# Rescheduling the vector engine's work in the mixer slots: spectral products and sums, inverse transforms with gating, and the GLA output-norm statistics

A Trainium2 kernel in raw Bass, reviewed for correctness before it was run.

## The reference

~~~python
import math
import jax
import jax.numpy as jnp
from jax import lax
import numpy as np
D_MODEL = 1024
BATCH = 1
SEQ = 256
DEPTH = 2
DEC_BATCH = 1
DEC_SEQ = 256
PAST_LEN = 128
GLA_HEADS = 4
GLA_DK = 64
GLA_DV = 128
GLA_KW = GLA_HEADS * GLA_DK
GLA_WIDTH = GLA_HEADS * GLA_DV
GLA_GATE_RANK = 16
GLA_GATE_TEMP = 16.0
GLA_CHUNK = 64
HY_WIDTH = D_MODEL - GLA_WIDTH
HY_ORDER = 2
HY_DIRS = 2
HY_SHORT = 3
HY_BANDS = 8
HY_EMB = 1 + 2 * HY_BANDS
HY_FFN = 64
HY_N_FILT = HY_ORDER * HY_DIRS * HY_WIDTH
HY_FAST_DECAY = 0.3
HY_SLOW_DECAY = 1.5
HY_DECAY_TARGET = 1e-2
D_FF = -(-8 * D_MODEL // (3 * 256)) * 256
NORM_EPS = 1e-6
IN_SIZES = (GLA_KW, GLA_KW, GLA_WIDTH, GLA_WIDTH, 2 * GLA_GATE_RANK, (HY_ORDER + 1) * HY_WIDTH)
IN_WIDTH = sum(IN_SIZES)
kernel_name = "hybrid_gla_hyena_encoder"
def rmsnorm(x, w):
    xf = x.astype(jnp.float32)
    y = xf * lax.rsqrt(jnp.mean(xf * xf, axis=-1, keepdims=True) + NORM_EPS)
    return (y * w.astype(jnp.float32)).astype(x.dtype)
def gla_chunk_scan(q, k, v, g):
    B, H, T, DK = q.shape
    DV = v.shape[-1]
    C = GLA_CHUNK
    NC = T // C
    def chunks(a):
        return jnp.moveaxis(a.reshape(B, H, NC, C, a.shape[-1]), 2, 0)
    qc, kc, vc, gc = chunks(q), chunks(k), chunks(v), chunks(g)
    bc = jnp.cumsum(gc, axis=-2)
    lower = jnp.tril(jnp.ones((C, C), dtype=bool))[:, :, None]
    def step(S, inp):
        qi, ki, vi, bi = inp
        o_inter = jnp.einsum('bhik,bhkv->bhiv', qi * jnp.exp(bi), S)
        diff = jnp.where(lower, bi[:, :, :, None, :] - bi[:, :, None, :, :], -jnp.inf)
        A = jnp.einsum('bhik,bhjk,bhijk->bhij', qi, ki, jnp.exp(diff))
        o = o_inter + jnp.einsum('bhij,bhjv->bhiv', A, vi)
        b_last = bi[:, :, -1:, :]
        S = jnp.exp(b_last[:, :, 0, :, None]) * S + jnp.einsum(
            'bhjk,bhjv->bhkv', ki * jnp.exp(b_last - bi), vi)
        return S, o
    S0 = jnp.zeros((B, H, DK, DV), jnp.float32)
    _, o = lax.scan(step, S0, (qc, kc, vc, bc))
    return jnp.moveaxis(o, 0, 2).reshape(B, H, T, DV)
def gla_group(q, k, v, r, g_lr, wg_f, bg_f, wg_b, bg_b, norm_w):
    B, T, _ = q.shape
    def heads(a, d):
        return a.reshape(B, T, GLA_HEADS, d).transpose(0, 2, 1, 3).astype(jnp.float32)
    qh = heads(q, GLA_DK) * (GLA_DK ** -0.5)
    kh = heads(k, GLA_DK)
    vh = heads(v, GLA_DV)
    lr_f, lr_b = jnp.split(g_lr, 2, axis=-1)
    def log_gate(z, w, b):
        return jax.nn.log_sigmoid(heads(z @ w + b, GLA_DK)) / GLA_GATE_TEMP
    g_f = log_gate(lr_f, wg_f, bg_f)
    g_b = log_gate(lr_b, wg_b, bg_b)
    rev = lambda a: jnp.flip(a, axis=2)
    o = gla_chunk_scan(qh, kh, vh, g_f) + rev(gla_chunk_scan(rev(qh), rev(kh), rev(vh), rev(g_b)))
    o = rmsnorm(o.transpose(0, 2, 1, 3), norm_w)
    return o.reshape(B, T, GLA_WIDTH).astype(r.dtype) * jax.nn.silu(r)
def short_conv_centred(u, w, b):
    T = u.shape[1]
    up = jnp.pad(u, ((0, 0), (1, 1), (0, 0)))
    return up[:, :T] * w[0] + up[:, 1:T + 1] * w[1] + up[:, 2:] * w[2] + b
def hyena_filters(L, w1, b1, freq1, w2, b2, freq2, w3):
    t = jnp.linspace(0.0, 1.0, L, dtype=jnp.float32)[:, None]
    pos_w = (2.0 * math.pi / L) * jnp.arange(L, dtype=jnp.float32)[:, None]
    bands = jnp.linspace(1e-4, HY_BANDS - 1.0, HY_BANDS, dtype=jnp.float32)
    feats = jnp.concatenate([t, jnp.cos(bands * pos_w), -jnp.sin(bands * pos_w)], axis=-1)
    feats = feats.astype(w1.dtype)
    hid = jnp.sin(freq1 * (feats @ w1 + b1))
    hid = jnp.sin(freq2 * (hid @ w2 + b2))
    filt = (hid @ w3).astype(jnp.float32).reshape(L, HY_ORDER, HY_DIRS, HY_WIDTH)
    max_decay = math.log(HY_DECAY_TARGET) / HY_FAST_DECAY
    min_decay = math.log(HY_DECAY_TARGET) / HY_SLOW_DECAY
    deltas = jnp.abs(jnp.linspace(min_decay, max_decay, HY_WIDTH, dtype=jnp.float32))
    filt = filt * jnp.exp(-t * deltas)[:, None, None, :]
    fwd, bwd = filt[:, :, 0], filt[:, :, 1]
    kern = jnp.concatenate([fwd, jnp.zeros_like(fwd[:1]), jnp.flip(bwd[1:], axis=0)], axis=0)
    return jnp.fft.rfft(kern, axis=0)
def fft_long_conv(u, k_freq, d):
    L = u.shape[1]
    uf = u.astype(jnp.float32)
    y = jnp.fft.irfft(jnp.fft.rfft(uf, n=2 * L, axis=1) * k_freq, n=2 * L, axis=1)[:, :L]
    return (y + uf * d.astype(jnp.float32)).astype(u.dtype)
def hyena_group(u, conv_w, conv_b, w1, b1, freq1, w2, b2, freq2, w3, skip, norm_w):
    u = short_conv_centred(u, conv_w, conv_b)
    v, x1, x2 = jnp.split(u, HY_ORDER + 1, axis=-1)
    k_freq = hyena_filters(u.shape[1], w1, b1, freq1, w2, b2, freq2, w3)
    z = x1 * fft_long_conv(v, k_freq[:, 0], skip[0])
    z = x2 * fft_long_conv(z, k_freq[:, 1], skip[1])
    return rmsnorm(z, norm_w)
def encoder_layer(x, norm_mix, w_in, gla_wg_f, gla_bg_f, gla_wg_b, gla_bg_b, gla_norm,
                  hy_conv_w, hy_conv_b, hy_w1, hy_b1, hy_freq1, hy_w2, hy_b2, hy_freq2, hy_w3,
                  hy_skip, hy_norm, w_out, norm_ffn, w_gate, w_up, w_down):
    h = rmsnorm(x, norm_mix)
    proj = jnp.einsum('btd,de->bte', h, w_in)
    q, k, v, r, g_lr, hy_in = jnp.split(proj, np.cumsum(IN_SIZES)[:-1].tolist(), axis=-1)
    o_gla = gla_group(q, k, v, r, g_lr, gla_wg_f, gla_bg_f, gla_wg_b, gla_bg_b, gla_norm)
    o_hy = hyena_group(hy_in, hy_conv_w, hy_conv_b, hy_w1, hy_b1, hy_freq1, hy_w2, hy_b2,
                       hy_freq2, hy_w3, hy_skip, hy_norm)
    x = x + jnp.einsum('bte,ed->btd', jnp.concatenate([o_gla, o_hy], axis=-1), w_out)
    h = rmsnorm(x, norm_ffn)
    ff = jax.nn.silu(h @ w_gate) * (h @ w_up)
    return x + ff @ w_down
def encoder_trunk(x, weights, norm_final):
    for layer in range(DEPTH):
        x = encoder_layer(x, *[w[layer] for w in weights])
    return rmsnorm(x, norm_final)
def setup_inputs(seed: int = 0) -> dict:
    key = jax.random.key(seed)
    keys = jax.random.split(key, 26)
    def nrm(i, shape, scale):
        return scale * jax.random.normal(keys[i], shape, jnp.float32)
    L = DEPTH
    return {
        'x_prompt': nrm(0, (BATCH, SEQ, D_MODEL), 1.0),
        'x_sample': nrm(1, (DEC_BATCH, DEC_SEQ, D_MODEL), 1.0),
        'norm_mix': 1.0 + nrm(2, (L, D_MODEL), 0.02),
        'w_in': nrm(3, (L, D_MODEL, IN_WIDTH), D_MODEL ** -0.5),
        'gla_wg_f': nrm(4, (L, GLA_GATE_RANK, GLA_KW), GLA_GATE_RANK ** -0.5),
        'gla_bg_f': nrm(5, (L, GLA_KW), 0.1),
        'gla_wg_b': nrm(6, (L, GLA_GATE_RANK, GLA_KW), GLA_GATE_RANK ** -0.5),
        'gla_bg_b': nrm(7, (L, GLA_KW), 0.1),
        'gla_norm': 1.0 + nrm(8, (L, GLA_DV), 0.02),
        'hy_conv_w': nrm(9, (L, HY_SHORT, (HY_ORDER + 1) * HY_WIDTH), 0.5),
        'hy_conv_b': nrm(10, (L, (HY_ORDER + 1) * HY_WIDTH), 0.02),
        'hy_w1': nrm(11, (L, HY_EMB, HY_FFN), HY_EMB ** -0.5),
        'hy_b1': nrm(12, (L, HY_FFN), 0.1),
        'hy_freq1': 1.0 + nrm(13, (L, HY_FFN), 0.02),
        'hy_w2': nrm(14, (L, HY_FFN, HY_FFN), HY_FFN ** -0.5),
        'hy_b2': nrm(15, (L, HY_FFN), 0.1),
        'hy_freq2': 1.0 + nrm(16, (L, HY_FFN), 0.02),
        'hy_w3': nrm(17, (L, HY_FFN, HY_N_FILT), 0.01),
        'hy_skip': nrm(18, (L, HY_ORDER, HY_WIDTH), 0.1),
        'hy_norm': 1.0 + nrm(19, (L, HY_WIDTH), 0.02),
        'w_out': nrm(20, (L, D_MODEL, D_MODEL), D_MODEL ** -0.5),
        'norm_ffn': 1.0 + nrm(21, (L, D_MODEL), 0.02),
        'w_gate': nrm(22, (L, D_MODEL, D_FF), D_MODEL ** -0.5),
        'w_up': nrm(23, (L, D_MODEL, D_FF), D_MODEL ** -0.5),
        'w_down': nrm(24, (L, D_FF, D_MODEL), D_FF ** -0.5),
        'norm_final': 1.0 + nrm(25, (D_MODEL,), 0.02),
    }
def reference(x_prompt, x_sample, norm_mix, w_in, gla_wg_f, gla_bg_f, gla_wg_b, gla_bg_b,
              gla_norm, hy_conv_w, hy_conv_b, hy_w1, hy_b1, hy_freq1, hy_w2, hy_b2, hy_freq2,
              hy_w3, hy_skip, hy_norm, w_out, norm_ffn, w_gate, w_up, w_down, norm_final):
    weights = (norm_mix, w_in, gla_wg_f, gla_bg_f, gla_wg_b, gla_bg_b, gla_norm,
               hy_conv_w, hy_conv_b, hy_w1, hy_b1, hy_freq1, hy_w2, hy_b2, hy_freq2, hy_w3,
               hy_skip, hy_norm, w_out, norm_ffn, w_gate, w_up, w_down)
    y_prompt = encoder_trunk(x_prompt, weights, norm_final)
    y_sample = encoder_trunk(x_sample, weights, norm_final)
    return (y_prompt, y_sample)
_drawn_inputs = setup_inputs
def setup_inputs(seed=0):
    import zlib
    import numpy as np
    out = dict(_drawn_inputs(seed))
    spreads = {}
    factors = {'gla_bg_f': 3.488,
     'gla_bg_b': 3.5,
     'gla_norm': 5.228,
     'hy_freq1': 3.156,
     'hy_freq2': 2.682,
     'hy_norm': 2.991,
     'norm_ffn': 2.913,
     'norm_final': 2.812}
    for name, (base, spread) in spreads.items():
        noise = np.random.default_rng([zlib.crc32(name.encode()), seed]).standard_normal(out[name].shape)
        drawn = base * np.exp(spread * noise) if base else spread * noise
        out[name] = jnp.asarray(drawn.astype(out[name].dtype))
    for name, factor in factors.items():
        out[name] = (out[name] * factor).astype(out[name].dtype)
    return out
~~~

## The kernel before

This version passed the check below.

Parts that the change does not touch are left out, as marked.

~~~python
import math
from contextlib import ExitStack
import numpy as np
import concourse.bass as bass
from concourse import mybir
F32 = mybir.dt.float32
F32R = mybir.dt.float32r
U8 = mybir.dt.uint8
ALU = mybir.AluOpType
ACT = mybir.ActivationFunctionType
P = 128
D_MODEL, SEQ, NSEQ, DEPTH = 1024, 256, 2, 2
TOK = SEQ * NSEQ
HEADS, DK, DV, RANK, TEMP = 4, 64, 128, 16, 16.0
HY, ORDERS = 512, 2
EMB, FFN_HY = 17, 64
D_FF = 2816
EPS = 1e-6
KT = D_MODEL // P
FT = D_FF // P
CT = HY // P
TT = TOK // P
HALF = D_MODEL // 2
U_GLR = 0
U_OUT = 25
U_FFN = U_OUT + KT
U_DOWN = U_FFN + 2 * FT
UNITS = U_DOWN + FT
RING, RAW = 3, 2
KINDS = (("glr", 0), ("q", 0), ("q", 1), ("k", 0), ("k", 1), ("v", 0), ("hv", 0), ("hv", 1), ("hv", 2), ("hv", 3),
         ("v", 1), ("x1", 0), ("x1", 1), ("x1", 2), ("x1", 3), ("v", 2), ("v", 3),
         ("x2", 0), ("x2", 1), ("x2", 2), ("x2", 3), ("r", 0), ("r", 1), ("r", 2), ("r", 3))
BRANCH = {"hv": 0, "x1": CT, "x2": 2 * CT}
EVACS = [sum(k in ("v", "r") for k, _ in KINDS[:t + 1]) for t in range(U_OUT)]
CONVS = [sum(k in BRANCH for k, _ in KINDS[:t + 1]) for t in range(U_OUT)]
GROUP = 3
OUT_BANKS = ((2, 3), (4, 5), (0, 1), (6, 7))
DOWN_BANKS = ((6, 7), (0, 1), (2, 3), (4, 5))
START_BANKS = ((0, 1), (2, 3), (6, 7), (4, 5))
FREE_BANKS = (0, 1, 6, 7)
LEVELS = (128, 64, 32, 16, 8, 4, 2, 1)
MASKED = (16, 8, 4, 2, 1)
BLOCK = 64
NEAR = 2 * MASKED[0]
STEPS = ((0,), (1, 2), (3, 4, 5), (6, 7))
STEP_OF = (0, 1, 1, 2, 2, 2, 3, 3)
PUTS = (0, 0, 0, 6)
FACT = 6
LA, FB = 2, 4
V_AT = {(7, 0): 0, (11, 1): 1, (16, 0): 2, (17, 0): 3}
T_AT = {(10, 0): 0, (12, 0): 1, (16, 1): 2, (19, 1): 3}
D_AT = {(10, 1): 0, (11, 0): 1, (15, 0): 2, (15, 1): 3, (18, 1): 4, (19, 0): 5, (21, 0): 6, (21, 1): 7}
B_AT = {(13, 0): 0, (14, 1): 1, (17, 1): 2, (18, 0): 3, (20, 0): 4, (20, 1): 5, (22, 1): 6, (23, 0): 7}
W3_AT = {(5, 0): (0, 0), (5, 1): (0, 1), (7, 1): (1, 0), (8, 0): (1, 1)}
S_AT = ({(6, 0): (0, 2), (6, 1): (2, 4), (8, 1): (4, 6), (9, 0): (6, 8)},
        {(0, 1): (0, 2), (1, 1): (2, 4), (2, 1): (4, 6), (3, 1): (6, 8)})
C_CW = 0
C_CB = C_CW + 3 * 12
C_GN = C_CB + 12
C_BG = C_GN + 1
C_HN = C_BG + HEADS
C_B1 = C_HN + CT
C_F1 = C_B1 + 1
C_B2 = C_F1 + 1
C_F2 = C_B2 + 1
C_Z = C_F2 + 1
C_MISC = C_Z + HEADS * P
C_W1 = C_MISC
C_W2 = C_W1 + FFN_HY
C_W3 = C_MISC + ORDERS * HY
N_PAR = C_W3 + ORDERS * HY
SKIP_ROW = 64
K_ID = 0
K_FEAT = K_ID + P + P // 2
K_DFT = K_FEAT + SEQ
K_INV = K_DFT + 4 * 2 * P
K_WIN = K_INV + 4 * P
N_CST = K_WIN + 2 * HY
COMPS = 4
F_NET1, F_NET2, F_W3A, F_W3B = 5, 8, 11, 14
def aside(g):
    n = g % UNITS
    if n in (U_FFN, U_FFN + 1):
        return n - U_FFN
    return n if n < 2 and g >= UNITS else None
RINGED = [g for g in range(DEPTH * UNITS) if aside(g) is None]
PLACE = {g: i for i, g in enumerate(RINGED)}
class Signal:
    def __init__(self, sem, per_layer):
        self.sem, self.per_layer = sem, per_layer
    def at(self, L, n):
        return L * self.per_layer + n
class Steps:
    def __init__(self, sem):
        self.sem, self.n = sem, 0
    def next(self):
        self.n += 1
        return self.n
def build(nc, x_d, units_d, par_d, cst_d, mask_d, gain_d, y_d):
    with ExitStack() as ctx:
# ... lines 101 to 109 left out
        def sem(name):
            return ctx.enter_context(nc.semaphore(name))
# ... lines 112 to 126 left out
        ones = sb("ones", P)
        oss = sb("oss", HEADS * TT)
        u_tok = sb("u_tok", 2 * HY, at=xs_at)[:, :].rearrange("p (t c) -> p t c", t=2)
        prod = sb("prod", 2 * HY, at=xs_at + 8 * HY)[:, :].rearrange("p (r c) -> p r c", r=2)
# ... lines 131 to 152 left out
        spec_at = place[0]
        spec = sb("spec", COMPS * HY)[:, :].rearrange("p (f c) -> p f c", f=COMPS)
        assert place[0] <= nc.sbuf_usable_end, (place[0], nc.sbuf_usable_end)
        hid_hi = sb("hid_hi", FT * TOK, F32R, at=mix)[:, :].rearrange("p (f t) -> p f t", f=FT)
        hid_lo = sb("hid_lo", FT * TOK, F32R, at=mix + 4 * FT * TOK)[:, :].rearrange("p (f t) -> p f t", f=FT)
        net_at = u_at + 8 * 4 * TOK
        assert mix + 8 * FT * TOK <= net_at
        ab = [t.rearrange("p (t k) c -> p t k c", t=2) for t in (spec, u[:, 8:12])]
        arg = sb("arg", SEQ, at=net_at)
        turn = sb("turn", SEQ, at=net_at + 4 * SEQ)
# ... lines 163 to 182 left out
        inv = cst[:, K_INV:K_WIN].rearrange("p (f t) -> p f t", f=4)
        even_odd = ((prod[:, 0], prod[:, 1]), (spec[:, 0], spec[:, 1]))
        win = cst[:, K_WIN:N_CST].rearrange("p (t c) -> p t c", t=2)
        ps = ctx.enter_context(nc.psum_tensor("ps", [P, 8, TOK], F32))
# ... lines 187 to 216 left out
        osq = Signal(sem("s_osq"), 4)
        osum = Signal(sem("s_osum"), 4)
        o_ms = Signal(sem("s_o_ms"), 1)
        o_rms = Signal(sem("s_o_rms"), 1)
        o_inv = Signal(sem("s_o_inv"), 1)
        osc = Signal(sem("s_osc"), 4)
        otp = Signal(sem("s_otp"), 4)
# ... lines 224 to 290 left out
        def _(sp):
# ... lines 292 to 300 left out
            for L in range(DEPTH):
                for n in range(UNITS):
                    load_unit(L * UNITS + n)
                    if L == 0 and n == 0:
                        sp.dma_start(par[:, :], par_d[0]).then_inc(s_par, 16)
                    if L == 0 and n == 1:
                        sp.dma_start(mask_f, mask_d).then_inc(s_mask, 16)
                        sp.dma_start(cst[:, K_DFT:N_CST], cst_d[:, K_DFT:N_CST]).then_inc(s_dft, 16)
                    if n == U_OUT - 3:
                        sp.wait_ge(xsd.sem, xsd.at(2 * L + 1, 0))
                        sp.wait_ge(abp.sem, abp.at(L, 8))
                        sp.dma_start(gain[:, :], gain_d[2 * L + 1]).then_inc(s_gain, 16)
                    if n == U_FFN + 4 and L + 1 < DEPTH:
                        sp.wait_ge(normed.sem, normed.at(L, 8))
                        sp.dma_start(par[:, :], par_d[L + 1]).then_inc(s_par, 16)
# ... lines 316 to 325 left out
        def _(act):
# ... lines 327 to 359 left out
            def norm(b, nxt):
# ... lines 361 to 368 left out
                x_round(b, 0)
                if not b:
                    hi_unit(nxt)
                x_square(b, 2)
# ... lines 373 to 377 left out
                x_round(b, 3)
                if not b:
                    hi_unit(nxt + 1)
            def round_tile(L, n):
# ... lines 382 to 496 left out
            for L in range(DEPTH):
                for slot in range(U_OUT):
                    if L == 0 and (slot - 1, 1) in S_AT[L]:
                        filter_copy(L, *S_AT[L][slot - 1, 1])
                    factors(L, slot, False)
                    hi_unit(L * UNITS + slot + 2)
                    factors(L, slot, True)
                    if L == 0 and slot == 1:
                        sine_of(L, 0, hid1, FFN_HY)
                    if (slot - 1, 1) in V_AT:
# ... lines 507 to 517 left out
                    if slot == 21:
                        act.wait_ge(o_ms.sem, o_ms.at(L, 1))
                        nc.scalar.activation(oss[:, :], oss[:, :], ACT.Sqrt).then_inc(o_rms.sem, 1)
                    if slot == 22:
                        act.wait_ge(o_inv.sem, o_inv.at(L, 1))
                        for h in range(HEADS):
                            for n in range(TT):
                                k = TT * h + n
                                last = nc.scalar.activation(v_tok[:, h, n], v_tok[:, h, n], ACT.Copy, scale=oss[:, k:k + 1])
                            last.then_inc(osc.sem, 1)
                        hyena_square(L, 0)
# ... lines 529 to 538 left out
                    if slot in (2, 3):
                        shift_sums(L, slot - 2)
                    if L == 0 and slot == 3:
                        sine_of(L, 1, hid_a, P)
                    if slot in (6, 7):
                        shift_sums(L, slot - 4)
                    if L == 0 and (slot, 0) in S_AT[L]:
                        filter_copy(L, *S_AT[L][slot, 0])
                    for h in range(HEADS):
                        if slot == 4 * h + 8:
                            near_copy(L, h)
                    evacuate(L, slot)
                    if L and (slot, 1) in S_AT[L]:
                        filter_copy(L, *S_AT[L][slot, 1])
                round_tile(L, 2)
# ... lines 554 to 592 left out
        def _(pool):
# ... lines 594 to 606 left out
            def exponents(L, slot):
                hp = step_at(slot - 3)
                if not hp:
                    return
                h, p = hp
# ... lines 612 to 652 left out
        def _(v):
            def x_add(b, tt):
                for n in range(2):
                    if n == 0:
                        v.wait_ge(outp.sem, outp.at(b - 1, tt + 1))
                    nc.vector.tensor_tensor(x[:, tt, half(n)], x[:, tt, half(n)], ps[:, norm_banks(b)[tt][n], :],
                                            ALU.add).then_inc(xres.sem, 1)
            def x_mean(b, tt):
                v.wait_ge(xsq.sem, xsq.at(b, 2 * tt + 1))
                nc.vector.tensor_scalar(rs[:, TT + tt:TT + tt + 1], ss[:, 2 * tt:2 * tt + 1], 1.0 / D_MODEL, EPS,
                                        ALU.mult, ALU.add).then_inc(xpre.sem, 1)
            def x_gain(b, tt):
                if tt == 0:
# ... lines 666 to 668 left out
                for n in range(2):
                    if b == 0:
                        v.wait_ge(s_x[tt], 16)
                    else:
                        v.wait_ge(xres.sem, xres.at(b - 1, 2 * tt + n + 1))
                    nc.vector.tensor_tensor(xs[:, tt % 2, half(n)], x[:, tt, half(n)], gain[:, half(n)], ALU.mult)\
                        .then_inc(xsd.sem, 1)
            def x_diagonal(b, tt):
                v.wait_ge(xrt.sem, xrt.at(b, tt + 1))
                a = dve.next()
                nc.vector.reciprocal(rs[:, tt:tt + 1], rs[:, tt:tt + 1]).then_inc(dve.sem, 1)
                v.wait_ge(dve.sem, a)
                nc.vector.tensor_scalar(diag[:, tt % 2], ident, rs[:, tt:tt + 1], None, ALU.mult).then_inc(xdg.sem, 1)
            def x_scale(b, tt):
                v.wait_ge(xrt.sem, xrt.at(b, tt + 1))
                a = dve.next()
                nc.vector.reciprocal(rs[:, tt:tt + 1], rs[:, tt:tt + 1]).then_inc(dve.sem, 1)
                if tt == 0:
                    v.wait_ge(s_gain, 16 * (b + 1))
                v.wait_ge(dve.sem, a)
                for n in range(2):
                    nc.vector.scalar_tensor_tensor(out=x[:, tt, half(n)], in0=x[:, tt, half(n)],
                                                   scalar=rs[:, tt:tt + 1], in1=gain[:, half(n)], op0=ALU.mult,
                                                   op1=ALU.mult).then_inc(xsd.sem, 1)
            def x_rest(b, tt, n):
                v.wait_ge(xhi.sem, xhi.at(b, 2 * tt + n + 1))
# ... lines 695 to 720 left out
            def reduce_turn(L, n, rows, bank, b, f):
# ... lines 722 to 727 left out
                nc.vector.tensor_scalar(t, ps[0:rows, bank, 0:SEQ], par[0:rows, b:b + 1], par[0:rows, f:f + 1],
                                        ALU.add, ALU.mult).then_inc(dve.sem, 1)
                v.wait_ge(dve.sem, a)
                magic = 1.5 * 2.0 ** 23
                a = dve.next()
                nc.vector.tensor_scalar(k, t, 1.0 / (2 * math.pi), magic, ALU.mult, ALU.add).then_inc(dve.sem, 1)
                v.wait_ge(dve.sem, a)
                a = dve.next()
                nc.vector.tensor_scalar(k, k, -magic, None, ALU.add).then_inc(dve.sem, 1)
                v.wait_ge(dve.sem, a)
                for c in TURN_PARTS:
                    a = dve.next()
                    nc.vector.scalar_tensor_tensor(out=t, in0=k, scalar=-c, in1=t, op0=ALU.mult,
                                                   op1=ALU.add).then_inc(dve.sem, 1)
                    v.wait_ge(dve.sem, a)
                nc.vector.tensor_scalar(t, t, PI_BELOW, -PI_BELOW, ALU.min, ALU.max).then_inc(turned.sem, 1)
            def hidden_pair(L):
                v.wait_ge(sine.sem, sine.at(L, 2))
                nc.vector.tensor_copy(hid_b[0:FFN_HY, :], hid_a[0:FFN_HY, :])
                a = dve.next()
                nc.vector.tensor_scalar(hid_b[FFN_HY:P, :], hid_a[FFN_HY:P, :], -1.0, None, ALU.mult)\
                    .then_inc(dve.sem, 1)
                v.wait_ge(dve.sem, a)
                nc.vector.memset(hid_a[FFN_HY:P, 0:1], 0.0).then_inc(hidab.sem, 1)
            def window(L, o, t):
                for k in range(2):
                    n = 2 * t + k
                    v.wait_ge(abp.sem, abp.at(L, 4 * o + n + 1))
                    nc.vector.tensor_tensor(ab[o][:, t, k], ps[:, w3_bank(L, n), :], win[:, t], ALU.mult)\
                        .then_inc(abw.sem, 1)
            def gate_parts(L):
                for h in range(HEADS):
                    v.wait_ge(zabs.sem, zabs.at(L, h + 1))
                    nc.vector.tensor_scalar(zneg[:, h], ps[:, 2 + h, :], par[:, C_BG + h:C_BG + h + 1], 0.0,
                                            ALU.add, ALU.min).then_inc(zmin.sem, 1)
                nc.vector.memset(bt.rearrange("p h (s t) -> p (h s) t", s=NSEQ)[DK:P, :, 0:1], 0.0)
            def evacuate(L, t):
# ... lines 765 to 768 left out
                for n in range(2):
                    h = 2 * i + n
                    rows = slice(DK * n, DK * n + DK)
                    nc.vector.tensor_scalar(fwd[0:DK, h], b[rows], scale, None, ALU.mult)
                    last = nc.vector.tensor_scalar(bwd[DK:P, h], b[rows], scale, None, ALU.mult)
                last.then_inc(qk.sem, 1)
            def gate_sums(L, h):
                v.wait_ge(zln.sem, zln.at(L, h + 1))
                v.wait_ge(zmin.sem, zmin.at(L, h + 1))
                for s in range(NSEQ):
                    cols = slice(SEQ * s, SEQ * s + SEQ)
                    last = nc.vector.tensor_tensor_scan(cum[:, h, cols], zneg[:, h, cols], zlog[:, h, cols],
                                                        0.0, ALU.add, ALU.subtract)
                last.then_inc(scan.sem, 1)
            def scaled(L, slot):
                hp = step_at(slot - 4)
                if not hp:
                    return
                h, p = hp
                if p == 0:
                    v.wait_ge(qk.sem, qk.at(L, 3 + h // 2))
                for l in STEPS[p]:
                    s, n = LEVELS[l], lvl(h, l)
                    v.wait_ge(fact.sem, fact.at(L, n + 1))
                    nc.vector.tensor_tensor(split(ring[:, n % FACT], s), pairs(h, s), split(ps[:, FB + n % 2, :], s),
                                            ALU.mult).then_inc(xld.sem, 1)
            def put_levels(L, slot):
                hp = step_at(slot - 5)
                if not hp or hp[1] < 2:
                    return
                h, p = hp
                v.wait_ge(pair.sem, pair.at(L, 4 * h + p + 1))
                if p == 2:
                    v.wait_ge(big.sem, big.at(L, h + 1))
                done = 10 * h + PUTS[p]
                for l in STEPS[p]:
                    for way in range(2):
                        if done:
                            v.wait_ge(put.sem, put.at(L, done))
                        nc.vector.copy_predicated(
                            near, mask[:, l - 3, way].unsqueeze(1).to_broadcast([P, TT, NEAR]),
                            ps[:, LA + way, level_cols(l)].rearrange("p (n c) -> p n c", n=TT))\
                            .then_inc(put.sem, 1)
                        done += 1
            def short_conv(L, t):
                kind, i = KINDS[t]
                if kind not in BRANCH:
                    return
                c = BRANCH[kind] + i
                b = ps[:, t % 2, :].rearrange("p (s t) -> p s t", s=NSEQ)
                v.wait_ge(mid.sem, mid.at(L, CONVS[t]))
                a = dve.next()
                nc.vector.scalar_tensor_tensor(out=u_seq[:, c, :, 1:SEQ], in0=b[:, :, 0:SEQ - 1],
                                               scalar=par[:, C_CW + c:C_CW + c + 1], in1=u_seq[:, c, :, 1:SEQ],
                                               op0=ALU.mult, op1=ALU.add).then_inc(dve.sem, 1)
                v.wait_ge(dve.sem, a)
                nc.vector.scalar_tensor_tensor(out=u_seq[:, c, :, 0:SEQ - 1], in0=b[:, :, 1:SEQ],
                                               scalar=par[:, C_CW + 24 + c:C_CW + 25 + c],
                                               in1=u_seq[:, c, :, 0:SEQ - 1],
                                               op0=ALU.mult, op1=ALU.add).then_inc(conv.sem, 1)
            def products(L, n):
                o, d = n // 4, n % 2
                ur, ui = ps[:, 6, :], ps[:, 7, :]
                kr, ki = kf[:, o, 2 * d], kf[:, o, 2 * d + 1]
                re, im = spec[:, 2 * d], spec[:, 2 * d + 1]
                v.wait_ge(ufp.sem, ufp.at(L, n + 1))
                if n:
                    v.wait_ge(yfd.sem, yfd.at(L, n))
                nc.vector.tensor_tensor(re, ur, kr, ALU.mult)
                nc.vector.tensor_tensor(prod[:, 0], ui, ki, ALU.mult)
                nc.vector.tensor_tensor(prod[:, 1], ur, ki, ALU.mult)
                nc.vector.tensor_tensor(im, ui, kr, ALU.mult).then_inc(prd.sem, 1)
                v.wait_ge(prd.sem, prd.at(L, n + 1))
                nc.vector.tensor_tensor(re, re, prod[:, 0], ALU.subtract)
                nc.vector.tensor_tensor(im, im, prod[:, 1], ALU.add).then_inc(yfd.sem, 1)
                if d:
                    v.wait_ge(yfd.sem, yfd.at(L, n + 1))
                    for c in range(2):
                        nc.vector.tensor_tensor(even_odd[0][c], spec[:, c], spec[:, 2 + c], ALU.add)
                    for c in range(2):
                        last = nc.vector.tensor_tensor(even_odd[1][c], spec[:, c], spec[:, 2 + c], ALU.subtract)
                    last.then_inc(folded.sem, 1)
            def gating(L, n):
                o, s, b = n // 4, n // 2 % 2, n % 2
                v.wait_ge(conv.sem, conv.at(L, CONVS[KINDS.index((("x1", "x2")[o], 2 * b + 1))]))
                v.wait_ge(invp.sem, invp.at(L, n + 1))
                z = u[:, 4 * (o + 1) + 2 * b:4 * (o + 1) + 2 * b + 2, SEQ * s:SEQ * s + SEQ]
                z = z.rearrange("p c (t e) -> p c t e", e=2)
                nc.vector.tensor_tensor(z, ps[:, 6 + b, :].rearrange("p (c e t) -> p c t e", c=2, e=2), z, ALU.mult)\
                    .then_inc(gated.sem, 1)
            def o_sum(L, h):
                v.wait_ge(osq.sem, osq.at(L, h + 1))
                nc.vector.tensor_reduce(oss[:, TT * h:TT * h + TT].rearrange("p (b t) -> p b t", b=2),
                                        ps[:, LA:LA + 2, SEQ:2 * SEQ].rearrange("p b (t c) -> p b t c", t=2),
                                        mybir.AxisListType.X, ALU.add).then_inc(osum.sem, 1)
            def o_gate(L, h):
                v.wait_ge(otp.sem, otp.at(L, h + 1))
                v.wait_ge(evac.sem, evac.at(L, EVACS[U_OUT - HEADS + h]))
                nc.vector.scalar_tensor_tensor(out=silu_r[:, h], in0=ps[:, 2 + h, :], scalar=par[:, C_GN:C_GN + 1],
                                               in1=silu_r[:, h], op0=ALU.mult, op1=ALU.mult).then_inc(normed.sem, 1)
            norm(0)
            v.wait_ge(s_mask, 16)
            nc.vector.tensor_copy(mask.rearrange("p l d c -> p (l d c)"), mask_f).then_inc(s_pre0, 1)
            v.wait_ge(s_pre0, 1)
            v.wait_ge(s_par, 16)
            for L in range(DEPTH):
                for slot in range(U_OUT):
                    if L == 0 and slot == 0:
                        reduce_turn(L, 0, FFN_HY, net_bank(L, 0), C_B1, C_F1)
                    if L == 0 and slot == 2:
                        reduce_turn(L, 1, P, net_bank(L, 1), C_B2, C_F2)
                    if L == 0 and (slot - 1, 1) in W3_AT:
                        window(L, *W3_AT[slot - 1, 1])
                    if (slot - 1, 1) in D_AT:
                        products(L, D_AT[slot - 1, 1])
                    if slot:
                        short_conv(L, slot - 1)
                    if (slot - 1, 1) in B_AT:
                        gating(L, B_AT[slot - 1, 1])
                    put_levels(L, slot)
                    scaled(L, slot)
                    if slot == 1:
                        gate_parts(L)
                    if slot == 2:
                        gate_sums(L, 0)
                    if KINDS[slot][0] in ("q", "k"):
                        evacuate(L, slot)
                    if slot in (2, 4, 5):
                        gate_sums(L, max(1, slot - 2))
                    if L == 0 and slot == 4:
                        hidden_pair(L)
                    if L == 0 and (slot, 0) in W3_AT:
                        if slot == 5:
                            v.wait_ge(s_dft, 16)
                        window(L, *W3_AT[slot, 0])
                    for h in range(HEADS):
                        if slot == 4 * h + 9:
                            o_sum(L, h)
                    if slot == 21:
                        v.wait_ge(osum.sem, osum.at(L, HEADS))
                        nc.vector.tensor_scalar(oss[:, :], oss[:, :], 1.0 / DV, EPS, ALU.mult, ALU.add)\
                            .then_inc(o_ms.sem, 1)
                    if slot == 22:
                        v.wait_ge(o_rms.sem, o_rms.at(L, 1))
                        nc.vector.reciprocal(oss[:, :], oss[:, :]).then_inc(o_inv.sem, 1)
                    if slot == 24:
                        o_gate(L, 0)
                        o_gate(L, 1)
                        o_gate(L, 2)
                    if (slot, 0) in D_AT:
                        products(L, D_AT[slot, 0])
                    if (slot, 0) in B_AT:
                        gating(L, B_AT[slot, 0])
                o_gate(L, 3)
                v.wait_ge(stat.sem, stat.at(L, 2))
                nc.vector.tensor_scalar(rstd, ps[:, 6, :], 1.0 / HY, EPS, ALU.mult, ALU.add).then_inc(hy_ms.sem, 1)
                v.wait_ge(hy_ms.sem, hy_ms.at(L, 1))
                nc.vector.reciprocal(rstd, rstd).then_inc(hy_inv.sem, 1)
                v.wait_ge(hy_rms.sem, hy_rms.at(L, 1))
                for c in range(CT):
                    nc.vector.scalar_tensor_tensor(out=u[:, 8 + c], in0=u[:, 8 + c],
                                                   scalar=par[:, C_HN + c:C_HN + c + 1], in1=rstd,
                                                   op0=ALU.mult, op1=ALU.mult).then_inc(normed.sem, 1)
                norm(2 * L + 1)
                for f in range(FT):
                    v.wait_ge(s_unit, L * UNITS + U_FFN + 2 * f + 2)
                    v.wait_ge(gate.sem, gate.at(L, f + 1))
                    if f >= 2:
                        v.wait_ge(hlo.sem, hlo.at(L, f - 1))
                    nc.vector.tensor_tensor(hid[:, f % 2], ps[:, 3 + 2 * (f % 2), :], sg[:, f % 2], ALU.mult)\
                        .then_inc(hidn.sem, 1)
                    if L + 1 < DEPTH:
                        if f == F_NET1:
                            v.wait_ge(s_par, 16 * (L + 2))
                            reduce_turn(L + 1, 0, FFN_HY, net_bank(L + 1, 0), C_B1, C_F1)
                        if f == F_NET2:
                            reduce_turn(L + 1, 1, P, net_bank(L + 1, 1), C_B2, C_F2)
                        if f == F_NET2 + 1:
                            hidden_pair(L + 1)
                        if f == F_W3A:
                            window(L + 1, 0, 0)
                            window(L + 1, 0, 1)
                        if f == F_W3B:
                            window(L + 1, 1, 0)
                            window(L + 1, 1, 1)
                if L + 1 < DEPTH:
                    norm(2 * L + 2)
                else:
                    norm_final(2 * L + 2)
        @block.tensor
        def _(pe):
            def passes(out, g, k, act_hi, act_lo, start, stop):
                hi, lo = (w_tile(g, part)[:, P * k:P * k + P] for part in range(2))
                nc.tensor.matmul(out, hi, act_hi, start=start, stop=False)
                nc.tensor.matmul(out, hi, act_lo, start=False, stop=False)
                return nc.tensor.matmul(out, lo, act_hi, start=False, stop=stop)
            def rows(banks, g, act_hi, act_lo, start, stop):
# ... lines 966 to 981 left out
            def x_turn(b, tt, release=False):
                pe.wait_ge(xdg.sem, xdg.at(b, tt + 1))
                for k in range(KT):
# ... lines 985 to 988 left out
                    if k % 4 == 3:
                        t.then_inc(xt.sem, 1)
                    elif k == 0 and release:
                        t.then_inc(s_unit, 1)
            def net_one(L):
# ... lines 994 to 1000 left out
            def filters(L, o, t):
                w3 = par[:, C_W3 + o * HY:C_W3 + (o + 1) * HY]
                skip = par[:, C_MISC + o * HY:C_MISC + (o + 1) * HY]
                for k in range(2):
                    n = 2 * t + k
                    if L == 0 and t:
                        pe.wait_ge(abw.sem, abw.at(L, 4 * o + k + 1))
                    elif L == 0 and o:
                        pe.wait_ge(kfc.sem, kfc.at(L, 4))
                        pe.wait_ge(vtc.sem, vtc.at(L, 1))
# ... lines 1011 to 1035 left out
            def level_step(L, h, p):
# ... lines 1037 to 1052 left out
                if p == 1:
                    if h:
                        pe.wait_ge(osum.sem, osum.at(L, h))
                    pe.wait_ge(cross.sem, cross.at(L, h + 1))
                    for n in range(TT):
# ... lines 1058 to 1130 left out
            def spectrum(L, n):
# ... lines 1132 to 1142 left out
                last.then_inc(ufp.sem, 1)
            def back(L, n):
                i, b = divmod(n, 2)
                pe.wait_ge(folded.sem, folded.at(L, i + 1))
                if i < 3:
                    pe.wait_ge(utc.sem, utc.at(L, 2 * i + 4))
                if i == 1:
                    pe.wait_ge(vtc.sem, vtc.at(L, HEADS))
                for c in range(2):
                    for e in range(2):
                        for f in range(2):
                            last = nc.tensor.matmul(ps[:, 6 + b, SEQ * c + P * e:SEQ * c + P * e + P],
                                                    even_odd[e][f][:, P * (2 * b + c):P * (2 * b + c) + P],
                                                    inv[:, 2 * e + f], start=f == 0, stop=f == 1)
                last.then_inc(invp.sem, 1)
            def sum_square(L, s):
                pe.wait_ge(sqd.sem, sqd.at(L, s + 1))
                pe.wait_ge(gated.sem, gated.at(L, 7))
                for c in range(CT):
                    last = nc.tensor.matmul(ps[:, 6, SEQ * s:SEQ * s + SEQ], ones[:, :], sq[:, s, c],
                                            start=c == 0, stop=c == CT - 1)
                last.then_inc(stat.sem, 1)
            def side(L, slot, at):
                if at == 1:
                    for h in range(HEADS):
                        if slot == 4 * h + 8:
                            attend(L, h)
                    hp = step_at(slot - 4)
                    if hp:
                        level_step(L, *hp)
                    if slot == 22:
                        turn_o(L, 0)
                        turn_o(L, 1)
                elif slot == 1:
                    low_rank_gates(L)
                if L == 0 and (slot, at) == (1, 1):
                    net_two(L)
                if L == 0 and (slot, at) in W3_AT:
                    filters(L, *W3_AT[slot, at])
                if (slot, at) in S_AT[L]:
                    filter_spectra(L, *S_AT[L][slot, at])
                if (slot, at) in V_AT:
                    turn_v(L, V_AT[slot, at])
                if (slot, at) in T_AT:
                    turn_tokens(L, T_AT[slot, at])
                if (slot, at) in D_AT:
                    spectrum(L, D_AT[slot, at])
                if (slot, at) in B_AT:
                    back(L, B_AT[slot, at])
                if (slot, at) == (23, 0):
                    turn_o(L, 2)
                    turn_o(L, 3)
                if (slot, at) == (23, 1):
                    if L == 0:
                        pe.wait_ge(s_ones, 1)
                    sum_square(L, 0)
                if (slot, at) == (24, 0):
                    sum_square(L, 1)
            for tt in range(TT - 1):
                x_turn(0, tt)
            for L in range(DEPTH):
                for t in range(U_OUT):
                    g = L * UNITS + t
                    if t == 0:
                        first_unit(2 * L, g, 0, 0)
                        x_turn(2 * L, TT - 1)
                        if L == 0:
                            pe.wait_ge(xlo.sem, xlo.at(0, 5))
                            net_one(0)
                        first_unit(2 * L, g, 0, 1).then_inc(s_unit, 1)
                        side(L, t, 0)
                        side(L, t, 1)
                        continue
                    pe.wait_ge(s_lo, g + 1)
                    if t >= 2:
                        kind = KINDS[t - 2][0]
                        if kind == "glr":
                            pe.wait_ge(glrt.sem, glrt.at(L, 1))
                        elif kind in BRANCH:
                            pe.wait_ge(conv.sem, conv.at(L, CONVS[t - 2]))
                        elif kind in ("q", "k"):
                            pe.wait_ge(qk.sem, qk.at(L, t - 2))
                        else:
                            pe.wait_ge(evac.sem, evac.at(L, EVACS[t - 2]))
                    for k in range(KT):
                        last = passes(ps[:, t % 2, :], g, k, h_hi[:, k], h_lo[:, k], k == 0, k == KT - 1)
                        if k == 3:
                            side(L, t, 0)
                    last.then_inc(s_unit, 1)
                    side(L, t, 1)
                b = 2 * L + 1
                for k in range(KT - GROUP):
                    g = L * UNITS + U_OUT + k
                    pe.wait_ge(s_lo, g + 1)
                    pe.wait_ge(alo.sem, alo.at(L, k + 1))
                    for tt in range(TT):
                        if k == 0 and tt < 2:
                            pe.wait_ge(normed.sem, normed.at(L, 2 * tt + 2))
                        if k == 0 and tt == 2:
                            pe.wait_ge(evac.sem, evac.at(L, EVACS[-1]))
                        if k == 0 and tt == 3:
                            pe.wait_ge(hy_ms.sem, hy_ms.at(L, 1))
                        a_hi, a_lo = (mg_hi[:, k], mg_lo[:, k]) if k < HEADS else (mh_hi[:, k - HEADS], mh_lo[:, k - HEADS])
# ... lines 1246 to 1262 left out
                for f in range(FT):
                    for j in range(2):
                        g = L * UNITS + U_FFN + 2 * f + j
                        if f == 0 and j == 0:
                            first_unit(b, g, 2, 0)
                            x_turn(b, TT - 1)
# ... lines 1269 to 1291 left out
                for f in range(FT - GROUP):
# ... lines 1293 to 1295 left out
                    for tt in range(TT):
                        if f == 0 and tt == 0 and L + 1 < DEPTH:
                            pe.wait_ge(abw.sem, abw.at(L + 1, 8))
                        if f == 0 and tt == 2:
                            pe.wait_ge(hidn.sem, hidn.at(L, FT))
                        last = rows(DOWN_BANKS[tt], g, hid_hi[:, f, tok(tt)], hid_lo[:, f, tok(tt)], f == 0, False)
                    last.then_inc(s_unit, 1)
                for tt in range(TT):
                    for f in range(FT - GROUP, FT):
# ... lines 1305 to 1312 left out
                        elif tt == TT - 1:
                            last.then_inc(s_unit, 1)
                    if tt in (1, 2) and L + 1 < DEPTH:
                        x_turn(b, tt - 1)
                if L + 1 < DEPTH:
                    x_turn(b, 2, release=True)
TURN_PARTS = (6.28125, 0.0019350051879882812, 3.019916050561733e-07)
PI_BELOW = 3.1415925
def constants():
# ... lines 1322 to 1327 left out
    dft = np.stack([np.cos(angle(f)), -np.sin(angle(f)), np.cos(angle(g)), np.sin(angle(g))])
    back = np.stack([dft[c, e::2].T for e in range(2) for c in range(2)]) * 2.0 / n
    dft = dft.reshape(COMPS, 2, P, P).transpose(2, 0, 1, 3).reshape(P, -1)
    back = back.transpose(1, 0, 2).reshape(P, -1)
    pos = np.linspace(0.0, 1.0, SEQ, dtype=np.float32)
    w = (np.float32(2.0 * math.pi / SEQ) * np.arange(SEQ, dtype=np.float32))[:, None]
# ... lines 1334 to 1339 left out
    mid[:EMB] = feats.T
    cst = np.concatenate([np.eye(P, P + P // 2), mid, dft, back, win], axis=1).astype(np.float32)
    masks = np.zeros((P, len(MASKED), 2, NEAR), np.float32)
    j, i = np.meshgrid(np.arange(P) % NEAR, np.arange(NEAR), indexing="ij")
# ... lines 1344 to 1350 left out
def pack_units(a, L):
# ... lines 1352 to 1355 left out
    cols = [np.tile(w_in[:, 1536:1568], (1, 4)) if kind == "glr" else w_in[:, first[kind] + P * i:first[kind] + P * i + P]
# ... lines 1357 to 1386 left out
def kernel(**inputs):
# ... lines 1388 to 1402 left out
    args = [nc.dram_tensor(n, v.shape, mybir.dt.from_np(v.dtype), kind="ExternalInput").ap()
            for n, v in arrays.items()]
    y = nc.dram_tensor("out_y", (TT, P, D_MODEL), F32, kind="ExternalOutput").ap()
# ... lines 1406 to 1410 left out
~~~

## The change

The change evens out the vector engine's load over the 25 projection slots. Each spectral product is split into its four multiplications (`products`) and a later `spectrum_sums` that combines and folds them, so the PSUM banks are released by the multiplications while the sums run in a quieter place given by `SUMS_AT`. The second-order inverse transforms are paired in `B_AT`, so that both halves of a sequence are transformed and gated together. The mean and reciprocal of the GLA output norm move to the head of slots 21 and 22, so that the scalar engine gets its inputs for the square root and the rescale sooner.

~~~diff
--- before.py
+++ after.py
@@ -49,9 +49,10 @@
 LA, FB = 2, 4
 V_AT = {(7, 0): 0, (11, 1): 1, (16, 0): 2, (17, 0): 3}
 T_AT = {(10, 0): 0, (12, 0): 1, (16, 1): 2, (19, 1): 3}
 D_AT = {(10, 1): 0, (11, 0): 1, (15, 0): 2, (15, 1): 3, (18, 1): 4, (19, 0): 5, (21, 0): 6, (21, 1): 7}
-B_AT = {(13, 0): 0, (14, 1): 1, (17, 1): 2, (18, 0): 3, (20, 0): 4, (20, 1): 5, (22, 1): 6, (23, 0): 7}
+B_AT = {(13, 0): (0,), (14, 1): (1,), (17, 1): (2,), (18, 0): (3,), (20, 1): (4, 5), (23, 0): (6, 7)}
+SUMS_AT = {11: 0, 12: 1, 15: 2, 16: 3, 19: 4, 20: 5, 21: 6, 22: 7}
 W3_AT = {(5, 0): (0, 0), (5, 1): (0, 1), (7, 1): (1, 0), (8, 0): (1, 1)}
 S_AT = ({(6, 0): (0, 2), (6, 1): (2, 4), (8, 1): (4, 6), (9, 0): (6, 8)},
         {(0, 1): (0, 2), (1, 1): (2, 4), (2, 1): (4, 6), (3, 1): (6, 8)})
 C_CW = 0
@@ -837,8 +838,11 @@
                 nc.vector.tensor_tensor(re, ur, kr, ALU.mult)
                 nc.vector.tensor_tensor(prod[:, 0], ui, ki, ALU.mult)
                 nc.vector.tensor_tensor(prod[:, 1], ur, ki, ALU.mult)
                 nc.vector.tensor_tensor(im, ui, kr, ALU.mult).then_inc(prd.sem, 1)
+            def spectrum_sums(L, n):
+                d = n % 2
+                re, im = spec[:, 2 * d], spec[:, 2 * d + 1]
                 v.wait_ge(prd.sem, prd.at(L, n + 1))
                 nc.vector.tensor_tensor(re, re, prod[:, 0], ALU.subtract)
                 nc.vector.tensor_tensor(im, im, prod[:, 1], ALU.add).then_inc(yfd.sem, 1)
                 if d:
@@ -878,16 +882,25 @@
                     if L == 0 and slot == 2:
                         reduce_turn(L, 1, P, net_bank(L, 1), C_B2, C_F2)
                     if L == 0 and (slot - 1, 1) in W3_AT:
                         window(L, *W3_AT[slot - 1, 1])
+                    if slot == 21:
+                        v.wait_ge(osum.sem, osum.at(L, HEADS))
+                        nc.vector.tensor_scalar(oss[:, :], oss[:, :], 1.0 / DV, EPS, ALU.mult, ALU.add)\
+                            .then_inc(o_ms.sem, 1)
+                    if slot == 22:
+                        v.wait_ge(o_rms.sem, o_rms.at(L, 1))
+                        nc.vector.reciprocal(oss[:, :], oss[:, :]).then_inc(o_inv.sem, 1)
                     if (slot - 1, 1) in D_AT:
                         products(L, D_AT[slot - 1, 1])
                     if slot:
                         short_conv(L, slot - 1)
-                    if (slot - 1, 1) in B_AT:
-                        gating(L, B_AT[slot - 1, 1])
+                    for n in B_AT.get((slot - 1, 1), ()):
+                        gating(L, n)
                     put_levels(L, slot)
                     scaled(L, slot)
+                    if slot in SUMS_AT and (slot, 0) not in D_AT:
+                        spectrum_sums(L, SUMS_AT[slot])
                     if slot == 1:
                         gate_parts(L)
                     if slot == 2:
                         gate_sums(L, 0)
@@ -903,23 +916,20 @@
                         window(L, *W3_AT[slot, 0])
                     for h in range(HEADS):
                         if slot == 4 * h + 9:
                             o_sum(L, h)
-                    if slot == 21:
-                        v.wait_ge(osum.sem, osum.at(L, HEADS))
-                        nc.vector.tensor_scalar(oss[:, :], oss[:, :], 1.0 / DV, EPS, ALU.mult, ALU.add)\
-                            .then_inc(o_ms.sem, 1)
-                    if slot == 22:
-                        v.wait_ge(o_rms.sem, o_rms.at(L, 1))
-                        nc.vector.reciprocal(oss[:, :], oss[:, :]).then_inc(o_inv.sem, 1)
                     if slot == 24:
                         o_gate(L, 0)
                         o_gate(L, 1)
                         o_gate(L, 2)
-                    if (slot, 0) in D_AT:
+                    if slot in SUMS_AT and (slot, 0) in D_AT:
+                        if slot in (11, 19):
+                            spectrum_sums(L, SUMS_AT[slot])
                         products(L, D_AT[slot, 0])
-                    if (slot, 0) in B_AT:
-                        gating(L, B_AT[slot, 0])
+                        if slot in (15, 21):
+                            spectrum_sums(L, SUMS_AT[slot])
+                    for n in B_AT.get((slot, 0), ()):
+                        gating(L, n)
                 o_gate(L, 3)
                 v.wait_ge(stat.sem, stat.at(L, 2))
                 nc.vector.tensor_scalar(rstd, ps[:, 6, :], 1.0 / HY, EPS, ALU.mult, ALU.add).then_inc(hy_ms.sem, 1)
                 v.wait_ge(hy_ms.sem, hy_ms.at(L, 1))
@@ -1186,10 +1196,10 @@
                 if (slot, at) in T_AT:
                     turn_tokens(L, T_AT[slot, at])
                 if (slot, at) in D_AT:
                     spectrum(L, D_AT[slot, at])
-                if (slot, at) in B_AT:
-                    back(L, B_AT[slot, at])
+                for n in B_AT.get((slot, at), ()):
+                    back(L, n)
                 if (slot, at) == (23, 0):
                     turn_o(L, 2)
                     turn_o(L, 3)
                 if (slot, at) == (23, 1):
~~~

## The check

The check is the build for the chip, then a run in the instruction-level simulator with its race detector on. The run must end, and the outputs must be finite and agree with the reference within bounds. The ways it can end:

A. it passes
B. a data race: two accesses to the same memory (SBUF, PSUM or DRAM) that nothing orders, a PSUM bank conflict among them
C. a semaphore race: a wait that different increments can meet, or an increment or clear that is not ordered with a wait and can change what the wait sees
D. deadlock or hang: instructions wait on each other for ever, whether the build finds the cycle, the simulator stops, or the run times out
E. NaN or inf turns up in an output or on the way
F. wrong values: finite, but they differ from the reference by more than the check allows
G. a read of memory that was never written or still holds another tile's data, or an access out of bounds
H. the build refuses the kernel: no space, an operand or instruction that the hardware rules do not allow, or a check of the builder such as low-precision accumulation
I. the chip stops the program with an error

## The review, before the run

**Spectral pipeline after the split.** The vector order, taken from `D_AT`, `SUMS_AT` and the branches, is:
- Slot 11: products 0, sums 0, products 1.
- Slot 12: sums 1.
- Slot 15: products 2, sums 2.
- Slot 16: products 3, sums 3.
- Slot 19: products 4, sums 4, products 5.
- Slot 20: sums 5.
- Slot 21: products 6, sums 6.
- Slot 22: products 7, sums 7.

Each of the eight runs once per layer and in order. `products(n)` waits `yfd.at(L, n)`, and sums n-1 is always earlier in the stream, so `prod` is not overwritten while still needed. `spectrum_sums` waits `prd.at(L, n + 1)`, which its own products have already issued.

**Fold buffers.** `even_odd` aliases `prod` and `spec[:, 0:2]`. Products 2, 4 and 6 overwrite what `back` reads. Before each of them the vector engine has run gating 1, 3 and 5, which wait `invp`. Gating 4 and 5 now stand early in slot 21, and products 6 late in it. This is safe.

**Banks 6 and 7.**
- `back` 4 and 5 at (20, 1) wait for `folded` 3, which comes from sums 5 in vector slot 20. They also wait `utc` 8, from the scalar engine's `turn_copy` 3, which follows `turn_tokens` 3 at (19, 1).
- `back` 6 and 7 at (23, 0) wait for `folded` 4 from slot 22.
- `sum_square` still waits `gated.at(L, 7)` before it writes bank 6, and gating 6 in slot 23 supplies it.
- The waits inside `spectrum` are not shown, but the order of gating and spectra is kept.

**Counts.** `gated`, `invp`, `folded`, `yfd` and `prd` receive the same number of increments per layer as before. Both users of `B_AT` now iterate over tuples, with `.get(..., ())` for absent keys.

**Reciprocal in slot 22.** It waits `o_rms`, which the scalar engine raises in its slot 21 after `o_ms`. Moving it earlier adds no circular wait of its own, provided `o_ms` was raised in slot 21.

**Mean in slot 21: the least trustworthy place.** The moved block is

`v.wait_ge(osum.sem, osum.at(L, HEADS))`

It now stands before `products(L, D_AT[slot - 1, 1])`, near the head of the slot body. `osum` is raised only in `o_sum`, by `.then_inc(osum.sem, 1)`, on this same vector engine. The calls are made under `if slot == 4 * h + 9`:
- h = 0 runs in slot 9.
- h = 1 runs in slot 13.
- h = 2 runs in slot 17.
- h = 3 runs in slot 21.

The fourth sum is therefore in slot 21 itself, and its loop stayed where it was, after `put_levels`, `scaled`, `evacuate` and `window`. In the old text the mean came directly after that loop, so the order held.

With L = 0 the wait needs `osum.at(0, 4)` = 4. When the vector stream arrives there, only heads 0 to 2 have been summed and the semaphore is 3. The fourth increment lies later in the same in-order stream, so the vector engine waits on an instruction that it can never reach. The `Signal` carries 4 per layer, and `o_sum` already accounts for all four, so no other engine appears to supply the missing one.

The other engines then stop. The scalar engine waits for `o_ms` in its slot 21. The tensor engine soon waits for `gated`, `conv` or `evac` counts that no longer come. The run cannot end.

**Does anything fail earlier?** Slots 0 to 20 of layer 0 contain only the reordered products, sums and inverse transforms checked above. Their waits order every shared buffer, so no race or bad value is expected before the stall. There is no new shape, dtype or operand for the build to refuse.

Chances: A 2%, B 1%, C 1%, D 95%, E 0%, F 0%, G 0%, H 1%, I 0%.

Forecast: D

## The result

The version deadlocked.

~~~text
DeadlockException: Deadlock detected!
simulate(): machine quiescent with 56 timeline(s) still parked — deadlock:
  core 0 I-160: parked on SemWait { wait: SyncWait { sync_type: semaphore, id: 115, ant_name: Some("s_lo"), wait_mode: sem_ge_imm, wait_value: Some(25), wait_reg: None }, receive_overhead_ns: 0 }
  core 0 I-2386: parked on SemWait { wait: SyncWait { sync_type: semaphore, id: 114, ant_name: Some("s_hi"), wait_mode: sem_ge_imm, wait_value: Some(25), wait_reg: None }, receive_overhead_ns: 35 }
  core 0 I-2388: parked on DeviceAcquire { device: Engine { engine: Pool, component: WAIT_STAGE }, role: OTHER, parts: DeviceParts { mask: 65535, mode: 0 } }
  core 0 I-2390: parked on DeviceAcquire { device: Engine { engine: Pool, component: WAIT_STAGE }, role: OTHER, parts: DeviceParts { mask: 65535, mode: 0 } }
  core 0 I-2392: parked on DeviceAcquire { device: Engine { engine: Pool, component: WAIT_STAGE }, role: OTHER, parts: DeviceParts { mask: 65535, mode: 0 } }
  core 0 I-2394: parked on DeviceAcquire { device: Engine { engine: Pool, component: WAIT_STAGE }, role: OTHER, parts: DeviceParts { mask: 65535, mode: 0 } }
  core 0 I-2396: parked on DeviceAcquire { device: Engine { engine: Pool, component: WAIT_STAGE }, role: OTHER, parts: DeviceParts { mask: 65535, mode: 0 } }
  core 0 I-2398: parked on DeviceAcquire { device: Engine { engine: Pool, component: WAIT_STAGE }, role: OTHER, parts: DeviceParts { mask: 65535, mode: 0 } }
  core 0 I-2400: parked on DeviceAcquire { device: Engine { engine: Pool, component: WAIT_STAGE }, role: OTHER, parts: DeviceParts { mask: 65535, mode: 0 } }
  core 0 I-2402: parked on DeviceAcquire { device: Engine { engine: Pool, component: WAIT_STAGE }, role: OTHER, parts: DeviceParts { mask: 65535, mode: 0 } }
  core 0 I-2410: parked on DeviceAcquire { device: Engine { engine: Pool, component: ISSUE_QUEUE }, role: OTHER, parts: DeviceParts { mask: 65535, mode: 0 } }
  core 0 I-3399: parked on SemWait { wait: SyncWait { sync_type: semaphore, id: 133, ant_name: Some("s_osum"), wait_mode: sem_ge_imm, wait_value: Some(4), wait_reg: None }, receive_overhead_ns: 7 }
  core 0 I-3401: parked on DeviceAcquire { device: Engine { engine: DVE, component: WAIT_STAGE }, role: OTHER, parts: DeviceParts { mask: 65535, mode: 0 } }
  core 0 I-3403: parked on DeviceAcquire { device: Engine { engine: DVE, component: WAIT_STAGE }, role: OTHER, parts: DeviceParts { mask: 65535, mode: 0 } }
  core 0 I-3405: parked on DeviceAcquire { device: Engine { engine: DVE, component: 
~~~

## The repair

A later version passed the same check. Against the failing version:

~~~diff
--- before.py
+++ after.py
@@ -877,22 +877,18 @@
             v.wait_ge(s_par, 16)
             for L in range(DEPTH):
                 for slot in range(U_OUT):
                     if L == 0 and slot == 0:
                         reduce_turn(L, 0, FFN_HY, net_bank(L, 0), C_B1, C_F1)
                     if L == 0 and slot == 2:
                         reduce_turn(L, 1, P, net_bank(L, 1), C_B2, C_F2)
                     if L == 0 and (slot - 1, 1) in W3_AT:
                         window(L, *W3_AT[slot - 1, 1])
-                    if slot == 21:
-                        v.wait_ge(osum.sem, osum.at(L, HEADS))
-                        nc.vector.tensor_scalar(oss[:, :], oss[:, :], 1.0 / DV, EPS, ALU.mult, ALU.add)\
-                            .then_inc(o_ms.sem, 1)
                     if slot == 22:
                         v.wait_ge(o_rms.sem, o_rms.at(L, 1))
                         nc.vector.reciprocal(oss[:, :], oss[:, :]).then_inc(o_inv.sem, 1)
                     if (slot - 1, 1) in D_AT:
                         products(L, D_AT[slot - 1, 1])
                     if slot:
                         short_conv(L, slot - 1)
                     for n in B_AT.get((slot - 1, 1), ()):
                         gating(L, n)
@@ -911,18 +907,22 @@
                     if L == 0 and slot == 4:
                         hidden_pair(L)
                     if L == 0 and (slot, 0) in W3_AT:
                         if slot == 5:
                             v.wait_ge(s_dft, 16)
                         window(L, *W3_AT[slot, 0])
                     for h in range(HEADS):
                         if slot == 4 * h + 9:
                             o_sum(L, h)
+                    if slot == 21:
+                        v.wait_ge(osum.sem, osum.at(L, HEADS))
+                        nc.vector.tensor_scalar(oss[:, :], oss[:, :], 1.0 / DV, EPS, ALU.mult, ALU.add)\
+                            .then_inc(o_ms.sem, 1)
                     if slot == 24:
                         o_gate(L, 0)
                         o_gate(L, 1)
                         o_gate(L, 2)
                     if slot in SUMS_AT and (slot, 0) in D_AT:
                         if slot in (11, 19):
                             spectrum_sums(L, SUMS_AT[slot])
                         products(L, D_AT[slot, 0])
                         if slot in (15, 21):
~~~

## Which parts matter

Each of these was run through the same check:

- only the part of the repair at lines 886 to 889 (from `if slot == 21:`) of the failing version: deadlocked, as before
- only the part of the repair at lines 920 to 920 (from `if slot == 24:`) of the failing version: deadlocked, as before

## Why

**The fault.** The change moved the mean of the GLA output norm from near the end of slot 21 to near the start of the slot body. Its first line there is `v.wait_ge(osum.sem, osum.at(L, HEADS))`. `osum` carries 4 per layer, so in the first layer `osum.at(0, 4)` is 0 * 4 + 4 = 4.

In the code shown, the only increment of `osum` is in `o_sum`, which issues on the vector engine. `o_sum` is called under `if slot == 4 * h + 9`, so heads 0, 1, 2 and 3 are summed in slots 9, 13, 17 and 21. The change left that loop where it was.

**Waiter and holder in code order.** In the vector stream for slot 21:
1. The moved wait for 4 comes first, before `products`, `short_conv`, `put_levels` and `scaled`.
2. The call `o_sum(L, 3)`, which makes the fourth increment, comes later in the same slot.

The waiter precedes the holder in one in-order stream. When the wait is reached, `osum` stands at 3, and the engine waits for an instruction queued behind it.

**How the message comes about.** The tool reports I-3399 parked on `s_osum` with `wait_value: Some(4)`. The next two, I-3401 and I-3403, are parked on the wait stage of the `DVE` engine, which fits the parked wait being on the vector engine, as the code has it.

The scalar engine's slot 21 calls `hi_unit(L * UNITS + slot + 2)`, which is unit 23 in the first layer, before it waits for `o_ms`. In the code shown, only the blocked block raises `o_ms`. Unit 24 would be handled in its slot 22, which it does not reach. That fits the parked wait for `s_hi` at 25 and the Pool instructions held behind it. It also fits the wait for `s_lo` at 25. The body of `hi_unit` is left out and the message is cut, so this chain is an inference.

**What the repair does.** It is one move in two pieces: the early block is removed at lines 886 to 889, and the same block is put back at line 920, after the `o_sum` loop. The fourth increment then precedes the wait for it.

The partial runs show that both pieces are needed:
- **Insertion alone** still deadlocked. The early wait is still in the stream.
- **Removal alone** still deadlocked. By the code, `o_ms` is then never raised, so the scalar engine stops in slot 21 and the vector engine's reciprocal in slot 22 waits for `o_rms`. The messages of these two runs are not printed.

The whole repair cures the fault: the mean keeps its wait and now runs after all four sums, and that version passed.

**What has nothing to do with it.** The repaired version keeps the split of `products` and `spectrum_sums`, the tuples in `B_AT`, `SUMS_AT`, and the early reciprocal in slot 22. None of these caused the deadlock. The reciprocal could move because its input depends on the mean in slot 21, one slot earlier.

**Not settled.** The evidence does not show which engine issued I-160, nor the parked entries after the cut.

## On a chip

The chip would hang as well: the vector engine's queue is in order, so a semaphore wait placed before an increment that it needs never ends. This rests on the code and on the Trainium skill's page "Debugging Trainium Hangs", which names an unsatisfiable set of semaphore waits as a cause of kernel hangs. It was not run on a chip.

## The review in hindsight

The review named the fault and its letter. The deciding step was to list the slots in which `o_sum` is called, 9, 13, 17 and 21, and to notice that the last is the slot whose head now waits for the full count: "The fourth increment lies later in the same in-order stream". The value it predicted, a wait for 4 in the first layer, is the one the tool printed for `s_osum`.

It also judged the early reciprocal harmless, "provided `o_ms` was raised in slot 21", and cleared the spectral reordering. The repaired version keeps all of these and passed. Its view that the scalar engine stops at `o_ms` is not printed in the cut message, but the parked wait for `s_hi` at 25 agrees with it.

## What to carry to other kernels

When a block with a semaphore wait is moved earlier in an engine's stream, find every increment that the wait counts, and check that those issued by the same engine still come before it. Evaluate the loop conditions to get the slot of the last increment; a producer in the same slot or trip must be compared by its place in the body. A wait that cannot be met without an increment lying behind it in the same in-order stream never ends, however the other engines run.
